# A change to a kernel

A Trainium2 kernel in raw Bass. Each change is traced through the code before it is run; then its result is given, and at the end why.

## The inputs

From the reference program:

~~~python
D_MODEL = 1024
BATCH = 1
SEQ = 512
DEPTH = 1
D_MIX = D_MODEL
D_LRU = D_MIX // 2
LRU_HEADS = 8
LRU_HEAD_DIM = D_LRU // LRU_HEADS
CONV_WIDTH = 4
LRU_C = 8.0
D_FOURIER = D_MIX - D_LRU
FOURIER_GROUPS = 4
FOURIER_GROUP_DIM = D_FOURIER // FOURIER_GROUPS
D_IN_PROJ = 2 * D_LRU + D_FOURIER
N_EXPERTS = 16
CAPACITY_FACTOR = 2
D_FF_EXPERT = 2 * D_MODEL
EPS = 1e-6
CHUNK = 64
LEFT_CHUNKS = 8
BAND_CHUNKS = LEFT_CHUNKS + 1
BAND = BAND_CHUNKS * CHUNK
N_HEADS = 8
HEAD_DIM = 64
ATTN_WIDTH = N_HEADS * HEAD_DIM
MAX_REL = 128
N_REL = CHUNK + MAX_REL
ATTN_SCALE = 1.0 / math.sqrt(HEAD_DIM)
NEG_INF = -1e30
SSM_WIDTH = 512
SSM_GROUP = 16
SSM_GROUPS = SSM_WIDTH // SSM_GROUP
SSM_STATE = 64
DT_MIN = 0.001
DT_MAX = 0.1
NORM_EPS = 1e-6
IN_COLS = 4 * ATTN_WIDTH + 2 * SSM_WIDTH + 2 * D_MODEL
SPLITS = list(np.cumsum([ATTN_WIDTH, ATTN_WIDTH, ATTN_WIDTH, ATTN_WIDTH, SSM_WIDTH, SSM_WIDTH, D_MODEL])[:])
_drawn_inputs = setup_inputs
def setup_inputs(seed=0):
    out = dict(first_inputs(seed))
    for name, value in second_inputs(seed + 1).items():
        if name != "x":
            out[name + "_2"] = value
    return out
def setup_inputs(seed=0):
    import zlib
    import numpy as np
    out = dict(_drawn_inputs(seed))
    spreads = {}
    factors = {'norm1_g': 3.136,
     'conv_b': 2.914,
     'lru_ba_f': 8.0,
     'lru_bx_f': 8.0,
     'lru_ba_b': 8.0,
     'lru_bx_b': 8.0,
     'norm2_g': 3.665,
     'normf_g': 2.712,
     'norm_gain_2': 8.0,
     'rel_bias_2': 8.0,
     'ssm_a_re_2': 64.0,
     'ssm_a_im_2': 64.0,
     'ssm_log_dt_2': 64.0,
     'ssm_b_re_2': 64.0,
     'ssm_b_im_2': 64.0,
     'ssm_c_re_2': 64.0,
     'ssm_c_im_2': 64.0,
     'b_glu_2': 53.947,
     'gate_bias_2': 40.359,
     'final_gain_2': 7.792}
    for name, (base, spread) in spreads.items():
        noise = np.random.default_rng([zlib.crc32(name.encode()), seed]).standard_normal(out[name].shape)
        drawn = base * np.exp(spread * noise) if base else spread * noise
        out[name] = __import__('jax').numpy.asarray(drawn.astype(out[name].dtype))
    for name, factor in factors.items():
        out[name] = (out[name] * factor).astype(out[name].dtype)
    return out
~~~

## The kernel

This version passes the check below. Parts that the changes do not touch are left out, as marked.

~~~python
from contextlib import ExitStack
import numpy as np
import concourse.bass as bass
from concourse import mybir
f32 = mybir.dt.float32
ALU = mybir.AluOpType
ACT = mybir.ActivationFunctionType
AX = mybir.AxisListType.X
P = 128
S = 512
D = 1024
TT = S // P
KT = D // P
LRU = D // 2
CT = LRU // P
CONV = 4
CONV_LEFT = CONV // 2
NE = 16
CAP = 2 * S // NE
FF = 2 * D
EPS = 1e-6
GELU_C = 0.7978845608028654
GELU_A = 0.044715
LRU_C = 8.0
HEADS, DH = 8, 64
NREL, CHUNK = 192, 64
SCALE = DH ** -0.5
REL = 256
GRP, SG, NS = 32, 16, 64
T8 = P // SG
NCH = S // T8
GP = GRP // 2
CGP = GP // CT
CG = 2 * CGP
# ... lines 35 to 39 left out
UNIT = 2048
RING = 12
RING2 = 5
B1_UNITS = 13
E_UNITS = 24
# ... lines 45 to 57 stand in the diff
        self.uses, self.told, self.of, self.turn = [0] * 8, [0] * 8, {}, 0
    def add(self, name, bank=None, unit=None):
        if bank is None:
            bank = self.turn
            self.turn = (self.turn + 1) % 8
        if unit is None:
            self.told[bank] += 1
            end = (self.bank_full[bank], self.told[bank])
        else:
            end = (self.unit_used, unit + 1)
        self.of[name] = (bank, self.uses[bank], end)
        self.uses[bank] += 1
    def bank(self, name):
        return self.of[name][0]
    def before(self, name):
        return self.of[name][1]
# ... lines 74 to 80 stand in the diff
        def area(name, off, *shape, parts=P):
            n = int(np.prod(shape))
            assert off >= 0 and off + n <= 53200, (name, off + n)
            ends[name] = off + n
            v = mem[0:parts, off:off + n]
            if len(shape) == 1:
                return v
            letters = "abcd"[:len(shape)]
            return v.rearrange(f"p ({' '.join(letters)}) -> p {' '.join(letters)}",
                               **dict(zip(letters[1:], shape[1:])))
        def flat(v):
            return v.rearrange("p a b -> p (a b)")
        ring = [area(f"ring{s}", s * UNIT, UNIT) for s in range(RING)]
        xres = area("xres", RING * UNIT, TT, D)
        nrm = area("nrm", ends["xres"], TT, D)
        hT = area("hT", ends["nrm"], KT, S)
        cols = area("cols", ends["hT"], NCOLS)
        cst = area("cst", ends["cols"], NCST)
        stat = area("stat", ends["cst"], 64)
        hbias = area("hbias", ends["stat"], 4 * CT + 3 * KT)
# ... lines 101 to 107 stand in the diff
        lrux = area("lrux", ends["mixT"], CT, S + CONV)
        conv = area("conv", ends["lrux"], CT, S)
        gt = area("gt", ends["conv"], 2, 4, S)
        four = flat(nrm).rearrange("p (t g c) -> p t g c", t=TT, g=CT)
        aff = area("aff", Z, TT, NE + 1)
        posT = area("posT", ends["aff"], TT, NE + 1)
# ... lines 114 to 121 left out
        score = area("score", ends["eo"], S, parts=NE)
        top = area("top", ends["score"], 8, parts=NE)
# ... lines 124 to 129 stand in the diff
        zaT = area("zaT", ends["v_s"], CT, S)
        zsT = area("zsT", ends["zaT"], CT, S)
# ... lines 132 to 163 stand in the diff
        def sem(name):
            return ctx.enter_context(nc.semaphore(name))
        ring_full = [sem(f"ring_full{s}") for s in range(RING)]
        unit_used = sem("unit_used")
        bank_full = [sem(f"bank_full{b}") for b in range(8)]
# ... lines 169 to 175 stand in the diff
            sem("pad_zero"), sem("halves"), sem("lam_exp"), sem("lam_ln"), sem("k_ready"))
        conv_ready, acts_ready, m2_ready, root_ready, lru_done = (
            sem("conv_ready"), sem("acts_ready"), sem("m2_ready"), sem("root_ready"), sem("lru_done"))
        gelu_in, gelu_tanh, gelu_done = sem("gelu_in"), sem("gelu_tanh"), sem("gelu_done")
        soft_in, soft_exp, aff_ready, pos_ready = (
            sem("soft_in"), sem("soft_exp"), sem("aff_ready"), sem("pos_ready"))
        sel_ready, tanh_ready, act_ready = sem("sel_ready"), sem("tanh_ready"), sem("act_ready")
        u_out, u_in, y_out, y_in = sem("u_out"), sem("u_in"), sem("y_out"), sem("y_in")
        prep_in, prep_exp, prep_sin, sin_arg = (
# ... lines 185 to 192 stand in the diff
        jobs = Jobs(bank_full, unit_used)
# ... lines 194 to 204 left out
        for o in range(8):
# ... lines 206 to 214 stand in the diff
        for b in range(8):
            jobs.uses[b] += NE * EU[b]
# ... lines 217 to 221 left out
            jobs.add(f"proj{n}", unit=M + n // 2 if n % 2 else None)
# ... lines 223 to 228 stand in the diff
                for q in range(TT):
                    jobs.add(f"score{i}_{q}")
# ... lines 231 to 235 left out
                jobs.add(f"pv{i}")
# ... lines 237 to 246 stand in the diff
            jobs.add(f"glu{n}", unit=M + 22 + n // 4 if n % 4 == 3 else None)
# ... lines 248 to 251 left out
        def full(eng, name):
            eng.wait_ge(*jobs.end(name))
        def was_read(eng, name):
            eng.wait_ge(bank_read[jobs.bank(name)], jobs.before(name) + 1)
        def read(name, ins):
            ins.then_inc(bank_read[jobs.bank(name)], 1)
# ... lines 258 to 271 left out
        def _(sp):
            def load(unit, src, inner):
                s = slot_of(unit)
                if unit >= MOE_END:
                    v = unit - MOE_END
                    last = max(u for u in range(MOE_END - RING, MOE_END) if u % RING == s) if v < RING2 else unit - RING2
                    sp.wait_ge(unit_used, last + 1)
# ... lines 279 to 284 stand in the diff
            load(6, wbd_d.rearrange("p (k n) -> p k n", n=P), P)
# ... lines 286 to 322 left out
        def _(pe):
            def start(name, **kw):
                b = jobs.bank(name)
                if jobs.before(name):
                    pe.wait_ge(bank_read[b], jobs.before(name))
                return bank[b]
            def finish(name, ins):
                who, _ = jobs.end(name)
                ins.then_inc(who, 1)
# ... lines 332 to 405 left out
            out_project("out", mixT, 9, (4, 6, 0, 2), lambda m0: m0 < CT and pe.wait_ge(lru_done, m0 + 2))
# ... lines 407 to 419 stand in the diff
                last = pe.transpose(b[0:NE, t * P:(t + 1) * P], aff[:, t, 0:NE], ident)
# ... lines 421 to 529 left out
            def ssm_tables(c):
                pe.wait_ge(wext_ready, c + 1)
                for i, name in enumerate(("st_re", "st_im")):
                    b = start(f"{name}_{c}")
# ... lines 534 to 550 stand in the diff
                was_read(pe, f"st_im_{c}")
                b = start(f"state{c}")
                for ri in range(2):
                    for g in range(CG):
                        r = 64 * (g % 2)
                        at = ri * 256 + (g // 2) * NCH
# ... lines 557 to 573 stand in the diff
                    head_scores(i)
# ... lines 575 to 588 left out
            for d in range(KT):
# ... lines 590 to 596 stand in the diff
                project(f"glu{n}", view(M + 22 + n // 4, 512), (n % 4) * P, yT, CT)
# ... lines 598 to 605 left out
        def _(act_e):
            steps = [0]
            def link(ins):
                steps[0] += 1
# ... lines 610 to 617 stand in the diff
                    if first is not None:
                        first(t)
                    act_e.activation(nrm[:, t, :], xres[:, t, :], ACT.Square,
                                     accum_out=stat[:, n0 + t:n0 + t + 1]).then_inc(square_sum, 1)
# ... lines 622 to 625 left out
            def copy_out(name, dst, src=None):
                full(act_e, name)
                read(name, act_e.activation(dst, bank[jobs.bank(name)][:, :] if src is None else src, ACT.Copy))
            squares(0, lambda t: act_e.wait_ge(x_in[t], 16))
# ... lines 630 to 642 left out
            for c in range(CT):
                for d in range(2):
# ... lines 645 to 647 left out
                    for j in range(2):
                        name = f"lru{c}_{2 * d + j}"
                        full(act_e, name)
                        read(name, act_e.activation(tile[:, j, :], bank[jobs.bank(name)][:, :], ACT.Tanh, scale=0.5,
                                                    bias=hbias[:, (2 * d + j) * CT + c:(2 * d + j) * CT + c + 1]))
# ... lines 653 to 655 left out
                    act_e.activation(tile[:, 3, :], tile[:, 0, :], ACT.Tanh, scale=kneg[:, k:k + 1],
                                     bias=kneg[:, k:k + 1]).then_inc(acts_ready, 1)
                act_e.wait_ge(gelu_in, c + 1)
                act_e.activation(lrux[:, c, 0:S], lrux[:, c, 0:S], ACT.Tanh, scale=GELU_C).then_inc(gelu_tanh, 1)
# ... lines 660 to 666 left out
            for t in range(TT):
                was_read(act_e, f"out{2 * t + 1}")
# ... lines 669 to 685 stand in the diff
                    act_e.wait_ge(bank_full[b], e * EF[b] + (moe_told[b] + n + 1))
# ... lines 687 to 693 stand in the diff
                    filled(5 + b, 0)
# ... lines 695 to 698 left out
            for t in range(TT):
                act_e.wait_ge(bank_read[(7, 2, 4, 6)[t]], jobs.before(f"yT{(7, 2, 4, 6)[t]}"))
                act_e.activation(nrm[:, t, :], xres[:, t, :], ACT.Square,
                                 accum_out=stat[:, 24 + t:25 + t]).then_inc(square_sum, 1)
            for t in range(TT):
                act_e.wait_ge(between, t + 1)
                act_e.activation(nrm[:, t, :], xres[:, t, :], ACT.Square,
                                 accum_out=stat[:, 32 + t:33 + t]).then_inc(square_sum, 1)
            scaled("yT", "gb2")
            act_e.wait_ge(prep_in, 1)
            act_e.activation(prep[:, 0, :], col("log_dt", 0, GP), ACT.Exp).then_inc(prep_exp, 1)
            act_e.wait_ge(prep_in, 2)
            act_e.activation(prep[:, 3, :], prep[:, 1, :], ACT.Exp).then_inc(prep_exp, 1)
            act_e.activation(prep[:, 4, :], prep[:, 1, :], ACT.Exp, scale=float(T8)).then_inc(prep_exp, 1)
            act_e.wait_ge(sin_arg, 1)
            act_e.activation(prep[:, 7, :], prep[:, 5, :], ACT.Sin, scale=0.5).then_inc(prep_sin, 1)
            act_e.activation(prep[:, 6, :], prep[:, 5, :], ACT.Sin).then_inc(prep_sin, 1)
# ... lines 716 to 722 stand in the diff
            for n in range(4):
# ... lines 724 to 730 left out
            for i in range(STEPS):
# ... lines 732 to 737 left out
                for n in range(2):
# ... lines 739 to 741 left out
                    if g < 2 * CT:
                        dst = (zaT if g < CT else zsT)[:, g % CT, :]
                        act_e.activation(dst, src, ACT.Tanh, scale=0.5).then_inc(th_ready, 1)
# ... lines 745 to 755 left out
                if i % 2 == 0 and i < 2 * CT:
                    for ri, name in enumerate(("st_re", "st_im")):
# ... lines 758 to 768 stand in the diff
                    full(act_e, f"score{HEADS - 1}_{TT - 1}")
                full(act_e, name)
                read(name, act_e.activation(ysT[:, n, :], bank[jobs.bank(name)][:, :], ACT.Tanh, scale=0.25,
                                            bias=hbias[:, 16 + CT + n:17 + CT + n]))
            for t in range(TT):
                was_read(act_e, f"fin{2 * t + 1}")
                act_e.activation(nrm[:, t, :], xres[:, t, :], ACT.Square,
                                 accum_out=stat[:, 48 + t:49 + t]).then_inc(square_sum, 1)
        @block.gpsimd
        def _(pool):
            steps = [0]
            def link(ins):
                steps[0] += 1
                ins.then_inc(pool_step, 1)
                pool.wait_ge(pool_step, steps[0])
# ... lines 784 to 800 left out
            pool.dma_start(gfb, gf_d.partition_broadcast(P)).then_inc(gf_in, 16)
            roots(8, TT)
# ... lines 803 to 819 stand in the diff
                    pool.dma_start(ubuf[t * SG:(t + 1) * SG, :, :],
                                   u_dram[c * P:(c + 1) * P, t, :].rearrange("(g c) j -> c g j", c=SG)).then_inc(u_in, 16)
            inputs(0)
            for c in range(CT):
                pool.wait_ge(pw_ready, 1)
                if c:
# ... lines 826 to 847 stand in the diff
                pool.wait_ge(y_out, 16 * T8 * (c + 1))
            full(pool, f"score{HEADS - 1}_{TT - 1}")
            for c in range(CT):
                pool.dma_start(yT[:, c, :], y_dram[c * P:(c + 1) * P, :, :].rearrange("p t j -> p (t j)")).then_inc(y_in, 16)
# ... lines 852 to 858 stand in the diff
            def link(ins):
                steps[0] += 1
                ins.then_inc(dve_step, 1)
                dve.wait_ge(dve_step, steps[0])
            def tt(out_, a, b, op):
                return dve.tensor_tensor(out_, a, b, op)
            def stt(out_, a, s, b, op0, op1):
                return dve.scalar_tensor_tensor(out_, a, s, b, op0, op1)
# ... lines 867 to 891 left out
            for c in range(CT):
# ... lines 893 to 909 left out
                stt(mixT[:, c, :], mixT[:, c, :], 0.5, gt[:, 0, 0, :], ALU.mult, ALU.mult).then_inc(lru_done, 1)
# ... lines 911 to 917 left out
            normalise(8, TT)
# ... lines 919 to 925 stand in the diff
            dve.memset(posT[:, :, NE:NE + 1], -1.0)
# ... lines 927 to 981 left out
            def p(n):
                return prep[:, n, :]
# ... lines 984 to 1026 left out
                return v.unsqueeze(2).to_broadcast([P, GP, SG])
            dve.wait_ge(bc_in, 16)
# ... lines 1029 to 1038 stand in the diff
            link(dve.memset(rots[:, :, 0:1], 0.0))
            n = 1
            while n < NCH:
# ... lines 1042 to 1050 left out
                link(tt(rots[:, :, hi], s0, s1, ALU.add))
# ... lines 1052 to 1068 stand in the diff
                link(tt(wr, wr, s, ALU.subtract))
                tt(wi, steps_of(pw_re), chans_of(bc[:, 1, :, :]), ALU.mult)
                link(tt(s, steps_of(pw_im), chans_of(bc[:, 0, :, :]), ALU.mult))
                tt(wi, wi, s, ALU.add).then_inc(wext_ready, 1)
            def states(c):
                cs = slice(c * CGP, (c + 1) * CGP)
# ... lines 1075 to 1078 left out
                t0, t1, t2, t3 = (tmp[:, i // 2, i % 2 * 256:i % 2 * 256 + 256].rearrange("p (g j) -> p g j", g=CGP)
# ... lines 1080 to 1084 left out
                tt(t3, vr, rs, ALU.mult).then_inc(bank_read[jobs.bank(name)], 1)
# ... lines 1086 to 1096 stand in the diff
                    q = slice(64 * a, 64 * a + 64)
# ... lines 1098 to 1105 left out
                dve.wait_ge(states_ready, c + 1)
# ... lines 1107 to 1113 stand in the diff
                        full(dve, f"probT{i - 1}_2")
                    for q in range(TT):
# ... lines 1116 to 1118 left out
                        near = min(nk, REL)
                        if nk > near:
                            dve.tensor_scalar(att[:, q, 0:nk - near], b[:, 0:nk - near], SCALE, col("rb_far", i),
                                              ALU.mult, ALU.add)
# ... lines 1123 to 1125 left out
                        dve.tensor_reduce(stat[:, 40 + q:41 + q], att[:, q, 0:nk], AX, ALU.max,
                                          negate=True).then_inc(max_ready, 1)
# ... lines 1128 to 1140 left out
                if i < HEADS:
                    name, r = f"pv{i}", slice(64 * (i % 2), 64 * (i % 2) + 64)
                    full(dve, name)
# ... lines 1144 to 1172 stand in the diff
                        input_table(i // 2 + 1)
# ... lines 1174 to 1178 left out
            for c in range(CT):
# ... lines 1180 to 1186 left out
                stt(ysT[:, c, :].rearrange("p (j t) -> p t j", t=T8), tmp[:, 1, :].rearrange("p (t j) -> p t j", t=T8),
                    0.25, zsT[:, c, :].rearrange("p (j t) -> p t j", t=T8), ALU.mult, ALU.mult).then_inc(glu_ready, 1)
            for d in range(KT):
# ... lines 1190 to 1195 left out
                tt(gaT[:, d, :], gaT[:, d, :], gsT[:, d, :], ALU.add).then_inc(merged, 1)
            residual("fin", 0.5)
            dve.wait_ge(gfin_in, 16)
            for t in range(TT):
# ... lines 1200 to 1206 stand in the diff
        return v.reshape(-1, P).T
    def pairs(v):
        return v.reshape(GP, 2, NS, -1).transpose(1, 2, 0, 3).reshape(P, GP, -1)
# ... lines 1210 to 1214 left out
    parts = {
# ... lines 1216 to 1218 left out
        "lam": np.concatenate([tiles(f["lru_lam_f"]), tiles(f["lru_lam_b"])], 1),
# ... lines 1220 to 1239 stand in the diff
    return {
        "x": f["x"][0], "cols": cols, "cst": cst, "wbd": bd.reshape(P, -1), "w_in": f["w_in"], "dft_s": dft_s,
# ... lines 1242 to 1248 stand in the diff
    import concourse.bacc as bacc
# ... lines 1250 to 1262 left out
~~~

## The check

Each version is built for the chip and then run in the instruction-level simulator with its race detector on. The run must end, and the outputs must be finite and agree with the reference within bounds. A version can fail by a data race, a semaphore race, a deadlock, NaN or inf, wrong values, a read of memory that it has not written, or a refusal by the build. The simulator fills memory that was never written with NaN and refuses most reads of bytes that still belong to an earlier tile.

## Change 1, to the kernel above

~~~diff
--- before.py
+++ after.py
@@ -45,13 +45,13 @@
 MOE_END = B1_UNITS + NE * E_UNITS
 COLS = [("g1", KT), ("g2", KT), ("gb2", KT), ("conv_w", CONV * CT), ("conv_b", CT),
         ("bias_lru", 4 * CT), ("lam", 2 * CT), ("b_glu", KT), ("gate_b", 2 * KT),
-        ("a_re", GP), ("a_im", GP), ("log_dt", GP), ("skip", GRP), ("rb_far", HEADS),
-        ("w_router", KT * NE)]
+        ("a_re", GP), ("a_im", GP), ("log_dt", GP), ("skip", CT), ("rb_far", HEADS),
+        ("w_router", KT * 2 * NE)]
 COL, NCOLS = {}, 0
 for _name, _w in COLS:
     COL[_name] = NCOLS
     NCOLS += _w
-NCST = 3 * P + CAP
+NCST = 3 * P + CAP + CG
 class Jobs:
     def __init__(self, bank_full, unit_used):
         self.bank_full, self.unit_used = bank_full, unit_used
@@ -74,7 +74,7 @@
     def end(self, name):
         return self.of[name][2]
 def build(nc, x, cols_d, cst_d, wbd_d, w_in, dft_s, w_out, w_gate, w_up, w_down, gf_d, w_in2, relp,
-          bc_d, cbd_d, w_glu, w_ao, w_so, w_out2, gfin_d, out, u_dram, y_dram):
+          bc_d, w_glu, w_ao, w_so, w_out2, gfin_d, out, u_dram, y_dram):
     with ExitStack() as ctx:
         mem = ctx.enter_context(nc.sbuf_tensor("mem", [P, 53200], f32))
         ends = {}
@@ -101,7 +101,8 @@
         kpos = area("kpos", ends["hbias"], 2 * CT)
         kneg = area("kneg", ends["kpos"], 2 * CT)
         Z = ends["kneg"]
-        ident, dft, slotrow = cst[:, 0:P], cst[:, P:3 * P], cst[:, 3 * P:NCST]
+        ident, dft, slotrow = cst[:, 0:P], cst[:, P:3 * P], cst[:, 3 * P:3 * P + CAP]
+        group_of = cst[:, 3 * P + CAP:NCST]
         def col(name, i=0, n=1):
             return cols[:, COL[name] + i:COL[name] + i + n]
         mixT = area("mixT", Z, 2 * CT, S)
@@ -124,6 +125,7 @@
         taken = area("taken", ends["top"], S, parts=NE)
         rank = area("rank", ends["taken"], S, parts=NE)
         ones = area("ones", ends["rank"], S, parts=NE)
+        logT = area("logT", ends["ones"], P)
         qT = area("qT", 0, CT, S)
         kT = area("kT", (RING2 + 1) * UNIT, CT, S)
         v_s = area("v_s", ends["kT"], TT, LRU)
@@ -132,32 +134,32 @@
         gaT = area("gaT", ends["zsT"], KT, S)
         assert ends["gaT"] <= RING * UNIT
         att = area("att", RING * UNIT + TT * D, TT, S)
-        ustage = flat(att).rearrange("p (c t j) -> p c t j", c=CT, t=T8)
         relb = area("relb", ends["att"], HEADS, REL)
         assert ends["relb"] <= ends["nrm"]
         pT = area("pT", Z, 10 * P)
         gfin = area("gfin", Z, D)
         rotc = area("rotc", ends["pT"], GP, NCH)
         rots = area("rots", ends["rotc"], GP, NCH)
-        decay = area("decay", ends["rots"], GP, NCH)
-        pw_re = area("pw_re", ends["decay"], GP, T8 + 1)
+        mag8 = area("mag8", ends["rots"], GP)
+        pw_re = area("pw_re", ends["mag8"], GP, T8 + 1)
         pw_im = area("pw_im", ends["pw_re"], GP, T8 + 1)
         pw_in = area("pw_in", ends["pw_im"], GP, T8 + 1)
         bc = area("bc", ends["pw_in"], 4, GP, SG)
-        cbd = area("cbd", ends["bc"], 2, GP, 2 * SG)
-        ubuf = area("ubuf", ends["cbd"], CG, NCH)
+        bbd = area("bbd", ends["bc"], 2, GP, 2 * SG)
+        uT = area("uT", ends["bbd"], CT, T8, NCH)
+        ubuf = area("ubuf", ends["uT"], CG, NCH)
         ybuf = area("ybuf", ends["ubuf"], CG, NCH)
         hbd = area("hbd", ends["ybuf"], 2, CGP, 2, NCH)
         tmp = area("tmp", ends["hbd"], 2, 512)
-        wext = area("wext", ends["tmp"], 2, CGP, (2 * T8 - 1) * SG)
-        wc = area("wc", ends["wext"], 2, CGP, T8 * SG)
+        wext = area("wext", ends["tmp"], 2, CGP, P)
+        wc = area("wc", ends["wext"], 2, CGP, (T8 + 1) * SG)
         st = area("st", ends["wc"], 2, CGP, P)
-        toep = area("toep", ends["st"], CG, P)
-        wcs = area("wcs", ends["toep"], CGP * T8 * SG)
+        kbd = area("kbd", ends["st"], T8 + 1, P)
         gsT = area("gsT", ends["tmp"], KT, S)
         gfb = area("gfb", ends["tmp"], D)
-        prep = area("prep", ends["wc"], 24, GP)
+        prep = area("prep", ends["wext"], 24, GP)
         prot = area("prot", ends["prep"], 2, GP, NCH // 2)
+        assert ends["gsT"] <= ends["kbd"] and ends["prot"] <= ends["kbd"] and ends["gfb"] <= ends["wext"]
         yT = qT
         ysT = kT
         bank = [ctx.enter_context(nc.psum_tensor(f"bank{b}", [P, 512], f32)) for b in range(8)]
@@ -169,7 +171,7 @@
         bank_read = [sem(f"bank_read{b}") for b in range(8)]
         x_in = [sem(f"x_in{t}") for t in range(TT)]
         cols_in, cst_in, gf_in, rel_in = sem("cols_in"), sem("cst_in"), sem("gf_in"), sem("rel_in")
-        bc_in, cbd_in, gfin_in = sem("bc_in"), sem("cbd_in"), sem("gfin_in")
+        bc_in, gfin_in = sem("bc_in"), sem("gfin_in")
         dve_step, act_step, pool_step = sem("dve_step"), sem("act_step"), sem("pool_step")
         square_sum, root_mean, normed = sem("square_sum"), sem("root_mean"), sem("normed")
         pad_zero, halves, lam_exp, lam_ln, k_ready = (
@@ -185,8 +187,8 @@
             sem("prep_in"), sem("prep_exp"), sem("prep_sin"), sem("sin_arg"))
         wext_ready, wc_ready, pw_ready, states_ready = (
             sem("wext_ready"), sem("wc_ready"), sem("pw_ready"), sem("states_ready"))
-        cbd_ready, yin_ready, ytanh_ready, y_ready = (
-            sem("cbd_ready"), sem("yin_ready"), sem("ytanh_ready"), sem("y_ready"))
+        bbd_ready, kbd_ready, ygelu_in, ytanh, y_ready = (
+            sem("bbd_ready"), sem("kbd_ready"), sem("ygelu_in"), sem("ytanh"), sem("y_ready"))
         max_ready, exp_ready, prob_ready = sem("max_ready"), sem("exp_ready"), sem("prob_ready")
         th_ready, glu_ready, merged = sem("th_ready"), sem("glu_ready"), sem("merged")
         between, final_ready, stored = sem("between"), sem("final_ready"), sem("stored")
@@ -206,9 +208,10 @@
             jobs.add(f"out{o}", unit=12 if o == 7 else None)
         for k in range(KT):
             jobs.add(f"h2T{k}", k)
-        jobs.add("logits", 0)
-        jobs.add("scoreT", 1)
-        jobs.add("posT", 2)
+        jobs.add("logitT", 0)
+        jobs.add("logits", 1)
+        jobs.add("scoreT", 2)
+        jobs.add("posT", 3)
         moe_uses, moe_told = list(jobs.uses), list(jobs.told)
         EU = [3, 2, 2, 1, 1, 2, 2, 2]
         EF = [3, 1, 1, 1, 1, 2, 2, 1]
@@ -223,6 +226,7 @@
         for u in range(2):
             for t in range(TT):
                 jobs.add(f"v{u}_{t}", unit=M + 6 + u if t == TT - 1 else None)
+        GELU_STEP = 2 * CT + 1
         STEPS = 12
         for i in range(STEPS):
             if i < HEADS:
@@ -237,10 +241,11 @@
             if i % 2 == 0 and 2 <= i <= 2 * CT:
                 jobs.add(f"ssm{i // 2 - 1}")
             if i % 2 == 0 and i < 2 * CT:
-                for name in ("st_re", "st_im", "toep0", "toep1"):
+                for name in ("st_re", "st_im", "lags"):
                     jobs.add(f"{name}_{i // 2}")
             if i % 2 == 1 and i < 2 * CT:
                 jobs.add(f"state{i // 2}")
+                jobs.add(f"near{i // 2}")
         for d in range(KT):
             jobs.add(f"ao{d}", unit=M + 20 + d // 4 if d % 4 == 3 else None)
         for n in range(8):
@@ -279,6 +284,8 @@
                 elif unit >= RING:
                     sp.wait_ge(unit_used, unit - RING + 1)
                 sp.dma_start(view(unit, inner), src).then_inc(ring_full[s], 16)
+            for t in range(TT):
+                sp.dma_start(xres[:, t, :], x[t * P:(t + 1) * P, :]).then_inc(x_in[t], 16)
             w_in_k = w_in.rearrange("(k p) n -> p k n", p=P)
             for u, c in enumerate((0, 1, 4, 5, 2, 3)):
                 load(u, w_in_k[:, :, 256 * c:256 * c + 256], 256)
@@ -407,13 +414,16 @@
             transposes("h2T", TT)
             for k in range(KT):
                 was_read(pe, f"h2T{k}")
+            b = start("logitT")
+            wr = col("w_router", 0, KT * 2 * NE).rearrange("p (k e) -> p k e", k=KT)
+            for k in range(KT):
+                for t in range(TT):
+                    last = pe.matmul(b[32 * t:32 * t + 32, 0:P], wr[:, k, :], hT[:, k, t * P:(t + 1) * P],
+                                     start=(k == 0), stop=(k == KT - 1))
+            finish("logitT", last)
+            was_read(pe, "logitT")
             b = start("logits")
-            wr = col("w_router", 0, KT * NE).rearrange("p (k e) -> p k e", k=KT)
-            for t in range(TT):
-                for k in range(KT):
-                    last = pe.matmul(b[:, t * NE:(t + 1) * NE], hT[:, k, t * P:(t + 1) * P], wr[:, k, :],
-                                     start=(k == 0), stop=(k == KT - 1))
-            finish("logits", last)
+            finish("logits", pe.transpose(b[:, 0:P], logT, ident))
             pe.wait_ge(aff_ready, 1)
             b = start("scoreT")
             for t in range(TT):
@@ -534,17 +544,14 @@
                     for g in range(CGP):
                         last = pe.transpose(b[:, g * P:(g + 1) * P], wext[:, i, g, 0:P], ident)
                     finish(f"{name}_{c}", last)
-                pe.wait_ge(cbd_ready, 1)
-                for half in range(2):
-                    b = start(f"toep{half}_{c}")
-                    for i in range(2):
-                        g = 2 * half + i
-                        o = b[:, 256 * i:256 * i + 256].rearrange("p (a t c) -> p a t c", a=2, t=T8)
-                        for t in range(T8):
-                            for ri in range(2):
-                                last = pe.matmul(o[:, :, t, :], wext[:, ri, g, (T8 - 1 - t) * SG:(T8 - 1 - t) * SG + P],
-                                                 cbd[:, ri, c * CGP + g, :], start=(ri == 0), stop=(ri == 1))
-                    finish(f"toep{half}_{c}", last)
+                pe.wait_ge(bbd_ready, 1)
+                pe.wait_ge(wc_ready, c + 1)
+                b = start(f"lags_{c}")
+                for ri in range(2):
+                    for g in range(CGP):
+                        last = pe.matmul(b[32 * g:32 * g + 32, 0:P], bbd[:, ri, c * CGP + g, :], wc[:, ri, g, 0:P],
+                                         start=(ri == 0), stop=(ri == 1))
+                finish(f"lags_{c}", last)
             def ssm_states(c):
                 pe.wait_ge(u_in, 16 * T8 * (c + 1))
                 was_read(pe, f"st_re_{c}")
@@ -557,17 +564,22 @@
                         last = pe.matmul(b[r:r + 64, at:at + NCH], st[:, ri, g // 2, r:r + 64], ubuf[:, g, :],
                                          start=True, stop=True)
                 finish(f"state{c}", last)
+                pe.wait_ge(kbd_ready, c + 1)
+                b = start(f"near{c}")
+                for lag in range(T8 + 1):
+                    n = (T8 - lag % T8) * NCH
+                    last = pe.matmul(b[:, S - n:S], kbd[:, lag, :],
+                                     uT[:, c, :, :].rearrange("p t j -> p (t j)")[:, 0:n],
+                                     start=(lag == 0), stop=(lag == T8))
+                finish(f"near{c}", last)
             def ssm_out(c):
                 pe.wait_ge(states_ready, c + 1)
-                pe.wait_ge(wc_ready, c + 1)
-                was_read(pe, f"toep0_{c}")
-                was_read(pe, f"toep1_{c}")
                 b = start(f"ssm{c}")
-                for g in range(CG):
-                    o = b[:, g * NCH:(g + 1) * NCH]
+                for g in range(CGP):
                     for ri in range(2):
-                        pe.matmul(o, wc[:, ri, g // 2, :], hbd[:, ri, g // 2, g % 2, :], start=(ri == 0), stop=False)
-                    last = pe.matmul(o, toep[:, g, :], ubuf[:, g, :], start=False, stop=True)
+                        last = pe.matmul(b[:, g * P:(g + 1) * P], wc[:, ri, g, SG:SG + P],
+                                         hbd[:, ri, g, :, :].rearrange("p a b -> p (a b)"),
+                                         start=(ri == 0), stop=(ri == 1))
                 finish(f"ssm{c}", last)
             for i in range(STEPS):
                 if i < HEADS:
@@ -590,7 +602,7 @@
                 if d % 4 == 0:
                     loaded(pe, M + 20 + d // 4)
                 project(f"ao{d}", view(M + 20 + d // 4, 512), (d % 4) * P, zaT, CT)
-            pe.wait_ge(y_in, 16 * CT)
+            pe.wait_ge(y_ready, CT)
             for n in range(8):
                 if n % 4 == 0:
                     loaded(pe, M + 22 + n // 4)
@@ -610,8 +622,6 @@
                 ins.then_inc(act_step, 1)
                 act_e.wait_ge(act_step, steps[0])
             act_e.dma_start(cst, cst_d).then_inc(cst_in, 16)
-            for t in range(TT):
-                act_e.dma_start(xres[:, t, :], x[t * P:(t + 1) * P, :]).then_inc(x_in[t], 16)
             act_e.dma_start(cols, cols_d).then_inc(cols_in, 16)
             def squares(n0, first=None):
                 for t in range(TT):
@@ -669,17 +679,18 @@
                 act_e.activation(nrm[:, t, :], xres[:, t, :], ACT.Square,
                                  accum_out=stat[:, 8 + t:9 + t]).then_inc(square_sum, 1)
             scaled("h2T", "g2")
+            copy_out("logitT", logT, bank[jobs.bank("logitT")][:, 0:P])
             act_e.wait_ge(soft_in, 1)
             b = bank[jobs.bank("logits")]
             for t in range(TT):
-                last = act_e.activation(aff[:, t, 0:NE], b[:, t * NE:(t + 1) * NE], ACT.Exp, bias=stat[:, 16 + t:17 + t],
+                last = act_e.activation(aff[:, t, 0:NE], b[:, 32 * t:32 * t + NE], ACT.Exp, bias=stat[:, 16 + t:17 + t],
                                         accum_out=stat[:, 20 + t:21 + t])
                 if t < TT - 1:
                     last.then_inc(soft_exp, 1)
             read("logits", last)
-            copy_out("scoreT", score, bank[1][0:NE, :])
+            copy_out("scoreT", score, bank[jobs.bank("scoreT")][0:NE, :])
             full(act_e, "posT")
-            read("posT", act_e.activation(posT[:, :, 0:NE], bank[2][:, 0:TT * NE].rearrange("p (t e) -> p t e", t=TT),
+            read("posT", act_e.activation(posT[:, :, 0:NE], bank[jobs.bank("posT")][:, 0:TT * NE].rearrange("p (t e) -> p t e", t=TT),
                                           ACT.Copy))
             with act_e.Fori(0, NE) as e:
                 def filled(b, n):
@@ -687,7 +698,6 @@
                 filled(0, 1)
                 act_e.activation(flat(gselT), bank[0][:, :], ACT.Copy).then_inc(bank_read[0], 1)
                 act_e.wait_ge(unit_used, e * E_UNITS + (B1_UNITS + 2 * KT - 1))
-                act_e.wait_ge(act_ready, 2 * e)
                 for b in range(2):
                     act_e.activation(th[:, b, :], bank[1 + b][:, :], ACT.Tanh, scale=0.5).then_inc(tanh_ready, 1)
                 for b in range(2):
@@ -716,7 +726,7 @@
             def staged(c):
                 name = f"proj{c}"
                 full(act_e, name)
-                read(name, act_e.activation(ustage[:, c, :, :],
+                read(name, act_e.activation(uT[:, c, :, :],
                                             bank[jobs.bank(name)][:, :].rearrange("p (j t) -> p t j", t=T8), ACT.Copy))
             for c in range(CT):
                 staged(c)
@@ -758,11 +768,15 @@
                         copy_out(f"{name}_{i // 2}", flat(st[:, ri, :, :]))
                 if i % 2 == 0 and 2 <= i <= 2 * CT:
                     c = i // 2 - 1
-                    name = f"ssm{c}"
-                    full(act_e, name)
-                    act_e.activation(tmp[:, 0, :], bank[jobs.bank(name)][:, :], ACT.Square).then_inc(yin_ready, 1)
-                    act_e.wait_ge(ytanh_ready, c + 1)
-                    act_e.activation(tmp[:, 0, :], tmp[:, 0, :], ACT.Tanh, scale=GELU_C).then_inc(yin_ready, 1)
+                    if c:
+                        act_e.wait_ge(y_out, 16 * T8 * c)
+                    copy_out(f"ssm{c}", flat(ybuf))
+                if i % 2 == 1 and i < 2 * CT:
+                    copy_out(f"near{i // 2}", uT[:, i // 2, :, :].rearrange("p t j -> p (t j)"))
+                if i == GELU_STEP:
+                    for c in range(CT):
+                        act_e.wait_ge(ygelu_in, c + 1)
+                        act_e.activation(tmp[:, c % 2, :], tmp[:, c % 2, :], ACT.Tanh, scale=GELU_C).then_inc(ytanh, 1)
             for n in range(CT):
                 name = f"glu{n}"
                 if n == 0:
@@ -803,17 +817,14 @@
             roots(24, 2 * TT)
             pool.wait_ge(bank_full[6], moe_told[6] + NE * EF[6])
             pool.dma_start(bc.rearrange("p a g c -> p (a g c)"), bc_d).then_inc(bc_in, 16)
-            pool.dma_start(cbd.rearrange("p a g c -> p (a g c)"), cbd_d).then_inc(cbd_in, 16)
             roots(32, 3 * TT)
             full(pool, f"yT{KT - 1}")
             for h in range(HEADS):
                 pool.dma_start(relb[:, h, :], bass.AP(tensor=relp.tensor, offset=h * (REL + P), ap=[[1, P], [1, REL]])
                                ).then_inc(rel_in, 16)
-            pool.wait_ge(cbd_in, 16)
-            pool.tensor_scalar(cbd[:, 1, :, :], cbd[:, 1, :, :], -1.0, None, ALU.mult).then_inc(cbd_ready, 1)
             for c in range(CT):
                 was_read(pool, f"proj{c}")
-            pool.dma_start(u_dram.rearrange("(c p) t j -> p c t j", p=P), ustage).then_inc(u_out, 16)
+            pool.dma_start(u_dram.rearrange("(c p) t j -> p c t j", p=P), uT).then_inc(u_out, 16)
             pool.wait_ge(u_out, 16)
             def inputs(c):
                 for t in range(T8):
@@ -826,22 +837,26 @@
                     full(pool, f"ssm{c - 1}")
                 cs = slice(c * CGP, (c + 1) * CGP)
                 def steps_of(pw):
-                    return pw[:, cs, 1:T8 + 1].unsqueeze(3).to_broadcast([P, CGP, T8, SG])
+                    return pw[:, cs, ts].unsqueeze(3).to_broadcast([P, CGP, ts.stop - ts.start, SG])
                 def chans_of(v):
-                    return v[:, cs, :].unsqueeze(2).to_broadcast([P, CGP, T8, SG])
-                wr = wc[:, 0, :, :].rearrange("p g (t c) -> p g t c", t=T8)
-                wi = wc[:, 1, :, :].rearrange("p g (t c) -> p g t c", t=T8)
-                sc = wcs.rearrange("p (g t c) -> p g t c", g=CGP, t=T8)
-                pool.tensor_tensor(wr, steps_of(pw_re), chans_of(bc[:, 2, :, :]), ALU.mult)
-                link(pool.tensor_tensor(sc, steps_of(pw_in), chans_of(bc[:, 3, :, :]), ALU.mult))
-                link(pool.tensor_tensor(wr, wr, sc, ALU.add))
-                pool.tensor_tensor(wi, steps_of(pw_in), chans_of(bc[:, 2, :, :]), ALU.mult)
-                link(pool.tensor_tensor(sc, steps_of(pw_re), chans_of(bc[:, 3, :, :]), ALU.mult))
-                pool.tensor_tensor(wi, wi, sc, ALU.subtract).then_inc(wc_ready, 1)
+                    return v[:, cs, :].unsqueeze(2).to_broadcast([P, CGP, ts.stop - ts.start, SG])
+                for ts in (slice(0, T8), slice(T8, T8 + 1)):
+                    wr, wi = (wc[:, k, :, ts.start * SG:ts.stop * SG].rearrange("p g (t c) -> p g t c", c=SG)
+                              for k in range(2))
+                    sc = flat(ybuf)[:, 0:CGP * (ts.stop - ts.start) * SG].rearrange("p (g t c) -> p g t c", g=CGP, c=SG)
+                    pool.tensor_tensor(wr, steps_of(pw_re), chans_of(bc[:, 2, :, :]), ALU.mult)
+                    link(pool.tensor_tensor(sc, steps_of(pw_in), chans_of(bc[:, 3, :, :]), ALU.mult))
+                    link(pool.tensor_tensor(wr, wr, sc, ALU.add))
+                    pool.tensor_tensor(wi, steps_of(pw_in), chans_of(bc[:, 2, :, :]), ALU.mult)
+                    link(pool.tensor_tensor(sc, steps_of(pw_re), chans_of(bc[:, 3, :, :]), ALU.mult))
+                    last = pool.tensor_tensor(wi, wi, sc, ALU.subtract)
+                    if ts.stop == T8:
+                        link(last)
+                last.then_inc(wc_ready, 1)
                 if c + 1 < CT:
-                    full(pool, f"ssm{c}")
+                    full(pool, f"state{c}")
                     inputs(c + 1)
-                pool.wait_ge(y_ready, c + 1)
+                was_read(pool, f"ssm{c}")
                 for t in range(T8):
                     pool.dma_start(y_dram[c * P:(c + 1) * P, t, :].rearrange("(g c) j -> c g j", c=SG),
                                    ybuf[t * SG:(t + 1) * SG, :, :]).then_inc(y_out, 16)
@@ -852,7 +867,6 @@
             full(pool, f"pv{HEADS - 1}")
             pool.dma_start(gfin, gfin_d.partition_broadcast(P)).then_inc(gfin_in, 16)
             roots(48, 4 * TT)
-            pool.wait_ge(y_in, 16 * CT)
         @block.vector
         def _(dve):
             steps = [0]
@@ -919,7 +933,7 @@
             full(dve, "logits")
             b = bank[jobs.bank("logits")]
             for t in range(TT):
-                last = dve.tensor_reduce(stat[:, 16 + t:17 + t], b[:, t * NE:(t + 1) * NE], AX, ALU.max, negate=True)
+                last = dve.tensor_reduce(stat[:, 16 + t:17 + t], b[:, 32 * t:32 * t + NE], AX, ALU.max, negate=True)
             last.then_inc(soft_in, 1)
             full(dve, f"mix{CT - 1}")
             dve.memset(aff[:, :, NE:NE + 1], 0.0)
@@ -1029,10 +1043,16 @@
             sc = [prot[:, i, :, 0:SG] for i in range(2)] + [prot[:, i, :, SG:2 * SG] for i in range(2)]
             cmul((bc[:, 0, :, :], bc[:, 1, :, :]), (bc[:, 0, :, :], bc[:, 1, :, :]),
                  (per_chan(p(13)), per_chan(p(15))), sc)
+            link(dve.memset(bbd.rearrange("p a g c -> p (a g c)"), 0.0))
+            for a in range(2):
+                q = slice(64 * a, 64 * a + 64)
+                for ri in range(2):
+                    last = dve.tensor_copy(bbd[q, ri, :, a * SG:(a + 1) * SG], bc[q, ri, :, :])
+            last.then_inc(bbd_ready, 1)
             for k in range(2, T8 + 1):
                 cmul((pw_re[:, :, k], pw_im[:, :, k]), (pw_re[:, :, k - 1], pw_im[:, :, k - 1]),
                      (pw_re[:, :, 1], pw_im[:, :, 1]), [p(17), p(18), p(19), p(20)])
-            dve.tensor_scalar(pw_in, pw_im, -1.0, None, ALU.mult).then_inc(pw_ready, 1)
+            dve.tensor_scalar(pw_in, pw_im, -1.0, None, ALU.mult)
             for _ in range(3):
                 cmul((p(9), p(6)), (p(9), p(6)), (p(9), p(6)), [p(17), p(18), p(19), p(20)])
             dve.memset(rotc[:, :, 0:1], 1.0)
@@ -1052,17 +1072,16 @@
                 n *= 2
                 if n < NCH:
                     cmul((p(9), p(6)), (p(9), p(6)), (p(9), p(6)), [p(17), p(18), p(19), p(20)])
-            link(dve.tensor_copy(decay, p(4).unsqueeze(2).to_broadcast([P, GP, NCH])))
-            link(dve.memset(decay[:, :, 0:1], 0.0))
-            dve.memset(mem[:, ends["ybuf"]:ends["hbd"]], 0.0)
-            link(dve.memset(mem[:, ends["tmp"]:ends["wext"]], 0.0))
+            dve.tensor_copy(mag8, p(4))
+            dve.memset(mem[:, ends["ybuf"]:ends["hbd"]], 0.0).then_inc(pw_ready, 1)
+            dve.wait_ge(pw_ready, 1)
             def input_table(c):
                 cs = slice(c * CGP, (c + 1) * CGP)
                 def steps_of(pw):
                     return pw[:, cs, T8 - 1::-1].unsqueeze(3).to_broadcast([P, CGP, T8, SG])
                 def chans_of(v):
                     return v[:, cs, :].unsqueeze(2).to_broadcast([P, CGP, T8, SG])
-                wr, wi = (wext[:, i, :, 0:T8 * SG].rearrange("p g (t c) -> p g t c", t=T8) for i in range(2))
+                wr, wi = (wext[:, i, :, :].rearrange("p g (t c) -> p g t c", t=T8) for i in range(2))
                 s = tmp[:, 1, :].rearrange("p (g t c) -> p g t c", g=CGP, t=T8)
                 tt(wr, steps_of(pw_re), chans_of(bc[:, 0, :, :]), ALU.mult)
                 link(tt(s, steps_of(pw_im), chans_of(bc[:, 1, :, :]), ALU.mult))
@@ -1086,11 +1105,11 @@
                 was_read(dve, name)
                 tt(t0, t0, t1, ALU.add)
                 link(tt(t2, t2, t3, ALU.subtract))
-                dc = decay[:, cs, :].rearrange("p g j -> p (g j)")
-                dve.tensor_tensor_scan(t1.rearrange("p g j -> p (g j)"), dc, t0.rearrange("p g j -> p (g j)"), 0.0,
-                                       ALU.mult, ALU.add)
-                link(dve.tensor_tensor_scan(t3.rearrange("p g j -> p (g j)"), dc, t2.rearrange("p g j -> p (g j)"), 0.0,
-                                            ALU.mult, ALU.add))
+                for g in range(CGP):
+                    dc = mag8[:, c * CGP + g:c * CGP + g + 1].to_broadcast([P, NCH])
+                    dve.tensor_tensor_scan(t1[:, g, :], dc, t0[:, g, :], 0.0, ALU.mult, ALU.add)
+                    last = dve.tensor_tensor_scan(t3[:, g, :], dc, t2[:, g, :], 0.0, ALU.mult, ALU.add)
+                link(last)
                 tt(t0, t1, rc, ALU.mult)
                 link(tt(t2, t3, rs, ALU.mult))
                 for a in range(2):
@@ -1107,7 +1126,10 @@
             input_table(0)
             dve.wait_ge(rel_in, 16 * HEADS)
             link(dve.memset(relb[0:CHUNK, :, 0:CHUNK], -1e30))
-            dve.wait_ge(u_out, 16)
+            def gelu_end(c):
+                dve.wait_ge(ytanh, c + 1)
+                stt(yT[:, c, :], tmp[:, c % 2, :], 1.0, yT[:, c, :], ALU.add, ALU.mult).then_inc(y_ready, 1)
+                dve.wait_ge(y_ready, c + 1)
             for i in range(STEPS):
                 if i < HEADS:
                     if i:
@@ -1144,29 +1166,30 @@
                     was_read(dve, f"gate{i // 2}")
                     z = zaT[r, i // 2, :]
                     read(name, stt(z, bank[jobs.bank(name)][r, :], 0.5, z, ALU.mult, ALU.mult))
-                if i % 2 == 0 and 2 <= i <= 2 * CT:
-                    c = i // 2 - 1
-                    name = f"ssm{c}"
-                    b = bank[jobs.bank(name)]
-                    dve.wait_ge(yin_ready, 2 * c + 1)
-                    link(dve.tensor_scalar(tmp[:, 0, :], tmp[:, 0, :], GELU_A, 1.0, ALU.mult, ALU.add))
-                    tt(tmp[:, 0, :], tmp[:, 0, :], b[:, :], ALU.mult).then_inc(ytanh_ready, 1)
-                    dve.wait_ge(yin_ready, 2 * c + 2)
+                if i % 2 == 0 and i < 2 * CT:
+                    c, name = i // 2, f"lags_{i // 2}"
+                    full(dve, name)
                     if c:
-                        dve.wait_ge(y_out, 16 * T8 * c)
-                    read(name, stt(flat(ybuf), tmp[:, 0, :], 1.0, b[:, :], ALU.add, ALU.mult))
+                        full(dve, f"near{c - 1}")
+                    dve.tensor_scalar(kbd[:, T8, :], ident, col("skip", c), None, ALU.mult)
+                    read(name, tt(kbd[:, 0:T8, :].rearrange("p d (g c) -> p d g c", g=CG),
+                                  bank[jobs.bank(name)][:, 0:P].rearrange("p (d c) -> p d c", d=T8).unsqueeze(2)
+                                  .to_broadcast([P, T8, CG, SG]),
+                                  group_of.unsqueeze(1).unsqueeze(3).to_broadcast([P, T8, CG, SG]), ALU.mult))
                     was_read(dve, name)
-                    dve.memset(stat[:, 63:64], 0.0).then_inc(y_ready, 1)
-                if i % 2 == 0 and i < 2 * CT:
-                    c = i // 2
-                    for half in range(2):
-                        name = f"toep{half}_{c}"
-                        full(dve, name)
-                        for k in range(4):
-                            g = 4 * half + k
-                            last = stt(toep[:, g, :], ident, col("skip", c * CG + g),
-                                       bank[jobs.bank(name)][:, k * P:(k + 1) * P], ALU.mult, ALU.add)
-                        read(name, last)
+                    dve.memset(stat[:, 63:64], 0.0).then_inc(kbd_ready, 1)
+                if i == GELU_STEP:
+                    for c in range(CT):
+                        y, near, s = yT[:, c, :], uT[:, c, :, :].rearrange("p t j -> p (t j)"), tmp[:, c % 2, :]
+                        dve.wait_ge(y_in, 16 * (c + 1))
+                        was_read(dve, f"near{c}")
+                        link(tt(y, y, near, ALU.add))
+                        link(tt(s, y, y, ALU.mult))
+                        link(dve.tensor_scalar(s, s, GELU_A, 1.0, ALU.mult, ALU.add))
+                        tt(s, s, y, ALU.mult).then_inc(ygelu_in, 1)
+                        if c:
+                            gelu_end(c - 1)
+                    gelu_end(CT - 1)
                 if i % 2 == 1 and i < 2 * CT:
                     states(i // 2)
                     if i // 2 + 1 < CT:
@@ -1200,7 +1223,7 @@
                 dve.wait_ge(root_mean, 4 * TT + t + 1)
                 stt(xres[:, t, :], xres[:, t, :], stat[:, 52 + t:53 + t], gfin, ALU.mult, ALU.mult).then_inc(final_ready, 1)
 _INS = ["x", "cols", "cst", "wbd", "w_in", "dft_s", "w_out", "w_gate", "w_up", "w_down", "gf", "w_in2",
-        "relp", "bc", "cbd", "w_glu", "w_ao", "w_so", "w_out2", "gfin"]
+        "relp", "bc", "w_glu", "w_ao", "w_so", "w_out2", "gfin"]
 def lay_out(i):
     f = {k: np.ascontiguousarray(np.asarray(v)) for k, v in i.items()}
     def tiles(v):
@@ -1220,20 +1243,17 @@
         "b_glu": tiles(f["b_glu_2"][0]), "gate_b": tiles(f["gate_bias_2"][0]),
         "a_re": pairs(f["ssm_a_re_2"][0])[:, :, 0], "a_im": pairs(f["ssm_a_im_2"][0])[:, :, 0],
         "log_dt": pairs(np.repeat(f["ssm_log_dt_2"][0][:, None], NS, 1))[:, :, 0],
-        "skip": np.tile(f["ssm_d_2"][0].reshape(GRP, SG).T, (T8, 1)),
+        "skip": tiles(f["ssm_d_2"][0]),
         "rb_far": np.repeat(f["rel_bias_2"][0][:, NREL - 1][None], P, 0),
-        "w_router": f["w_router"].reshape(KT, P, NE).transpose(1, 0, 2).reshape(P, -1),
+        "w_router": np.pad(f["w_router"].reshape(KT, P, NE).transpose(1, 0, 2), ((0, 0), (0, 0), (0, NE))).reshape(P, -1),
     }
     cols = np.concatenate([parts[n] for n, _ in COLS], 1)
     c_re, c_im = (f[n][0].transpose(0, 2, 1) for n in ("ssm_c_re_2", "ssm_c_im_2"))
     bc = np.stack([pairs(f["ssm_b_re_2"][0]), pairs(f["ssm_b_im_2"][0]), pairs(c_re), pairs(c_im)], 1)
-    cbd = np.zeros((P, 2, GP, 2, SG), np.float32)
-    for j, c in enumerate((pairs(c_re), pairs(c_im))):
-        for a in range(2):
-            cbd[64 * a:64 * a + 64, j, :, a] = c[64 * a:64 * a + 64]
     n = np.arange(P)
     ang = 2 * np.pi * (np.outer(n, n) % P) / P
-    cst = np.concatenate([np.eye(P), np.cos(ang), np.sin(ang), np.tile(np.arange(CAP), (P, 1))], 1).astype(np.float32)
+    cst = np.concatenate([np.eye(P), np.cos(ang), np.sin(ang), np.tile(np.arange(CAP), (P, 1)),
+                          np.arange(P)[:, None] // SG == np.arange(CG)[None]], 1).astype(np.float32)
     n = np.arange(S)
     ang = 2 * np.pi * (np.outer(n, n) % S) / S
     dft_s = (np.stack([np.cos(ang), -np.sin(ang)]) / np.sqrt(S * P)).astype(np.float32)
@@ -1242,7 +1262,7 @@
         "w_out": f["w_out"], "w_gate": f["w_gate"], "w_up": f["w_up"], "w_down": f["w_down"],
         "gf": f["normf_g"], "w_in2": f["w_in_2"][0],
         "relp": np.pad(f["rel_bias_2"][0], ((0, 0), (CHUNK, REL + P - CHUNK - NREL)), mode="edge"),
-        "bc": bc.reshape(P, -1), "cbd": cbd.reshape(P, -1), "w_glu": f["w_glu_2"][0], "w_ao": f["w_attn_out_2"][0],
+        "bc": bc.reshape(P, -1), "w_glu": f["w_glu_2"][0], "w_ao": f["w_attn_out_2"][0],
         "w_so": f["w_ssm_out_2"][0], "w_out2": f["w_out_2"][0], "gfin": f["final_gain_2"],
     }
 def kernel(**inputs):
~~~

### Trace

1. The diff, hunk by hunk.
 - `COLS`: `skip` 32→4 columns, `w_router` 128→256; `NCST` +8.
 - `build`: `cbd_d` removed; `group_of` cut from `cst`; `logT` added after `ones`.
 - Areas: `mag8`, `bbd`, `uT`, `kbd` replace `decay`, `cbd`, `ustage`, `toep`, `wcs`; `wext` shrinks, `wc` grows, `prep` moves to `wext`.
 - Semaphores: `bbd_ready`, `kbd_ready`, `ygelu_in`, `ytanh`; `y_ready` reused.
 - Jobs: `logitT` in bank 0, `logits`, `scoreT`, `posT` one bank later; `lags_c`, `near_c` replace the two `toep` jobs; `GELU_STEP` = 9.
 - SP now loads `xres`; ACT no longer does.
 - PE: transposed router, `lags`, `near`, shorter `ssm_out`, and `glu` waits on `y_ready`.
 - ACT: `logT` copy, `act_ready` wait removed, `ybuf` and `near` copies, GELU tanh.
 - Pool: `wc` in two slices with `ybuf` as scratch; earlier `inputs`; final `y_in` wait removed.
 - DVE: `bbd`, `mag8` scans, `kbd`, GELU over `yT`.
 - Host: tables to match.

2. Space in float32 elements. `cols` is 408 and `cst` 456, so `Z` = 36864+408+456+64+40+16 = 37848. Then `pT` ends 39128, `rots` 41176, `mag8` 41192, `pw_in` 41624, `bc` 42648, `bbd` 43672, `uT` 45720, `ubuf` 46232, `ybuf` 46744, `hbd` 47768, `tmp` 48792, `wext` 49816, `wc` 50968, `st` 51992, `kbd` 53144. The limit is 53200, so 56 elements (224 bytes per partition) remain. `gsT` ends 51864, `prot` 50200, `gfb` 48792: the new assert holds.

3. Router. `b[32 * t:32 * t + 32, 0:P]` has four outputs in four quadrants of one bank, with k outermost. Does the second `start` clear the first group? The Trainium skill's PSUM page states that clearing is per bank and quadrant, so the groups are independent. The host pads 16 experts to 32, so all 128 rows of `logT` are written. The transpose puts tile t at columns 32t, and both DVE and ACT read `32 * t:32 * t + NE`. `was_read(pe, "logitT")` orders the transpose after the copy into `logT`.

4. The removed `act_e.wait_ge(act_ready, 2 * e)`: can `th` of expert e be overwritten while DVE reads that of e−1? ACT passes `filled(5 + b, 0)` late in iteration e−1. If those banks hold the down projection, PE has already consumed the products made from `th`. The producers are in omitted lines, so no finding rests here.

5. Tables. `bbd` is zeroed behind `link`, then filled for a = 0 and 1, and `last.then_inc(bbd_ready, 1)` precedes PE's wait. `pw_ready` is now raised by the final memset, after the last reads of `prep` and `prot`, so Pool's `wc` does not overwrite live scratch. `mag8` copies `p(4)` before that.

6. Does Pool scratch in `ybuf` collide with outgoing stores? At c = 1 the first write of `sc` comes after `pool.wait_ge(y_out, 16 * T8 * (c + 1))` at the end of trip c = 0, which stands inside the loop: 128 of 128. ACT writes `ybuf` only after `ssm{c}`, which PE issues after `lags_c` waited for `wc_ready` c+1; the scratch reads precede that. ACT also waits `16 * T8 * c`. Closed.

7. `lags`: output row 32g+16a+c, columns (lag, channel). The sum is Re(B)·Re(CA^d) − Im(B)·Im(CA^d), since `wc[:, 1]` carries the minus sign. `kbd` masks it by `group_of`, whose row p is one at p//16. `near`: lag 0 covers n = 512 with `start`; lag 3 covers n = 320 into columns 192:512; lag 8 again n = 512 with the skip diagonal. Values agree. `kbd` is rewritten only after `full(dve, f"near{c - 1}")`.

8. `ubuf` reload: `full(pool, f"state{c}")` suffices, because `state` is now its only reader. The load counts 128(c+1) are exact: PE passed `u_in` for c before `state{c}` completed, so no two batches are open together.

9. `uT` overwritten by `copy_out(f"near{...}")`: the DRAM store finished at `pool.wait_ge(u_out, 16)`, before `inputs(0)`, and `near` waits for its full bank. Closed.

10. Is there a cycle at step 9? DVE waits for `y_in`. Pool needs `ssm3` copied by ACT at i = 8 and `score7_3` from i = 7. ACT then waits for `ygelu_in` at i = 9. All predecessors lie in earlier steps, so no cycle appears. `tmp` alternates by c % 2, and `gelu_end(c - 1)` finishes before slot reuse. Whether `gsT` writes in omitted lines touch `tmp` at step 9 is not visible; the unchanged GLU code uses `tmp[:, 1, :]` even later.

11. `y_in`. Pool runs `for c in range(CT): pool.dma_start(yT[:, c, :], ...).then_inc(y_in, 16)` with no wait between the four, so all are in flight together on one semaphore. PE formerly waited `16 * CT` = 64, which only all four can meet. Now DVE does `dve.wait_ge(y_in, 16 * (c + 1))`: 16, 32, 48, 64.

12. Does 16 mean that chunk 0 has landed? The Trainium skill's DMA page states that the 16 engines post +1 each independently and that, with two DMAs in flight on one semaphore, such a wait can pass on the later DMA's early increments. For example, 12 from chunk 0 and 4 from chunk 1 meet the first wait with part of `yT[:, 0, :]` missing. Issue order on Pool's queue does not repair this. `link(tt(y, y, near, ALU.add))` then reads and overwrites the same bytes. `was_read(dve, f"near{c}")` orders only `uT`. Nothing else orders chunk 0 before this read, so the question follows through to a failure.

13. Other shared DMA counters are waited at the total of what is open (`rel_in` at 16·8, `u_in`, `y_out`), and `x_in` has one semaphore per tile. The moved `xres` loads keep those.

14. Ranking: the ambiguous partial wait on `y_in` is the one fault followed through; its 16, 32 and 48 can be met by increments of different DMAs on any schedule that leaves the four open. The rest closes or is hidden. The forecast is that the race detector refuses the wait on `y_in`. The remaining chance of passing is that the detector takes DMAs of one Pool queue as completing in order.

Verdict before the run: it fails with a semaphore race (chance of passing: 24 in 100).

### Result

The version failed with a semaphore race.

~~~text
SemaphoreRace: DVE (I-4147) waits for semaphore $168 y_in >= 16, which can be met by Pool (I-3010) (incremented it to 16) and also by Pool (I-3013) (incremented it to 64): on hardware the wait may pass after either.
~~~

## Trying a fix

Steps 11 and 12 found this fault. DVE (I-4147) is the chunk 0 wait for `y_in >= 16`; Pool (I-3010) and Pool (I-3013), which brings 64, are likely the first and last of four open loads. Each chunk needs its own count, which keeps the GELU going chunk by chunk.

~~~diff
--- before.py
+++ after.py
@@ -183,5 +183,6 @@
             sem("soft_in"), sem("soft_exp"), sem("aff_ready"), sem("pos_ready"))
         sel_ready, tanh_ready, act_ready = sem("sel_ready"), sem("tanh_ready"), sem("act_ready")
-        u_out, u_in, y_out, y_in = sem("u_out"), sem("u_in"), sem("y_out"), sem("y_in")
+        u_out, u_in, y_out = sem("u_out"), sem("u_in"), sem("y_out")
+        y_in = [sem(f"y_in{c}") for c in range(CT)]
         prep_in, prep_exp, prep_sin, sin_arg = (
             sem("prep_in"), sem("prep_exp"), sem("prep_sin"), sem("sin_arg"))
@@ -864,5 +865,5 @@
             full(pool, f"score{HEADS - 1}_{TT - 1}")
             for c in range(CT):
-                pool.dma_start(yT[:, c, :], y_dram[c * P:(c + 1) * P, :, :].rearrange("p t j -> p (t j)")).then_inc(y_in, 16)
+                pool.dma_start(yT[:, c, :], y_dram[c * P:(c + 1) * P, :, :].rearrange("p t j -> p (t j)")).then_inc(y_in[c], 16)
             full(pool, f"pv{HEADS - 1}")
             pool.dma_start(gfin, gfin_d.partition_broadcast(P)).then_inc(gfin_in, 16)
@@ -1182,5 +1183,5 @@
                     for c in range(CT):
                         y, near, s = yT[:, c, :], uT[:, c, :, :].rearrange("p t j -> p (t j)"), tmp[:, c % 2, :]
-                        dve.wait_ge(y_in, 16 * (c + 1))
+                        dve.wait_ge(y_in[c], 16)
                         was_read(dve, f"near{c}")
                         link(tt(y, y, near, ALU.add))
~~~

Each `y_in[c]` now receives 16 from one load only, so its wait can be met by nothing else. Three more semaphores are created; by the printed declarations and number $168 the total stays below 256. No order of engines changes and no memory moves. The remaining risk is a later fault that the first one hid, or a use of `y_in` in a left-out line, which is unlikely. Chance of passing: 85 in 100.

The patched version passed the check.

The run confirms that four counts end the race and that the build takes three more semaphores; the patched version was not run on a chip. The patch cures the fault: 16 on `y_in[c]` needs all of its load's increments. All four loads stay open together and the GELU stays chunk by chunk, so it gives up only three semaphores. Waiting once for `16 * CT` on DVE before the chunks would also do, without that overlap.

## Why change 1 failed

The deciding rule is on the Trainium skill's DMA page: the engines of a DMA post their +1 independently, and with two DMAs in flight on one semaphore the later one can fill a partial count. The kernel before the change had the same four loads, but waited only at their total: `pe.wait_ge(y_in, 16 * CT)`, and Pool again at its end.

On a chip the result could be wrong: `link(tt(y, y, near, ALU.add))` could read parts of `yT` that still hold old `qT` bytes, or a late write could replace the sum. The same page reports stale reads of this kind on trn2; this kernel was not run on a chip.

The trace in hindsight. The forecast before the first run was right. Steps 11 and 12 decided it.

Step 1, "`prep` moves to `wext`", is false: it starts at `ends["wext"]`, where `wc` begins. Step 2 has three wrong ends. "`gsT` ends 51864" should be 48792 + 4096 = 52888; "`prot` 50200" is the end of `prep`, and `prot` ends at 51224; "`gfb` 48792" is its start, and it ends at 49816. The assert still holds against 53144 and 49816.

Step 4 rested on left-out lines; the patched version also lacks that wait and passed. Step 10's doubt about `gsT` and `tmp` closes by arithmetic: `gsT` starts where `tmp` ends. The result settles step 14's doubt: the checker does not take the four DMAs as completing in order.

To carry over. When a wait for the total of several in-flight DMAs on one semaphore is split into partial waits, check whether a later DMA's increments can meet each partial count. If they can, wait for the total, use one DMA or one semaphore per piece, or issue the later DMA only after the earlier one's full count has been waited for.
